# A change to a kernel

A Trainium2 kernel in raw Bass. Each change is traced through the code before it is run; then its result is given, and at the end why.

## The inputs

From the reference program:

~~~python
D_MODEL = 1024
BATCH = 1
SEQ = 512
DEPTH = 1
CHUNK = 64
GMLP_BLOCK = 128
GMLP_GROUPS = 8
GMLP_WIDTH = D_MODEL
GMLP_GROUP_WIDTH = GMLP_WIDTH // GMLP_GROUPS
HEAD_DIM = 64
N_HEADS = D_MODEL // HEAD_DIM
N_KV_HEADS = 4
WINDOW = 128
WINDOW_CHUNKS = WINDOW // CHUNK
ATTN_WIDTH = N_HEADS * HEAD_DIM
KV_WIDTH = N_KV_HEADS * HEAD_DIM
IN_SPLITS = (GMLP_WIDTH, GMLP_WIDTH, ATTN_WIDTH, KV_WIDTH, KV_WIDTH, D_MODEL, D_MODEL)
IN_WIDTH = sum(IN_SPLITS)
N_GROUPS = 4
EXPERTS_PER_GROUP = 8
N_EXPERTS = N_GROUPS * EXPERTS_PER_GROUP
TOP_K = 2
D_EXPERT = D_MODEL // 2
EPS = 1e-6
NEG_INF = -1e30
kernel_name = "hybrid_gmlp_swa_hmoe_block"
_drawn_inputs = setup_inputs
def setup_inputs(seed: int = 0) -> dict:
    key = jax.random.key(seed)
    ks = jax.random.split(key, 24)
    f32 = jnp.float32
    L = DEPTH
    def nrm(k, shape, scale):
        return jax.random.normal(k, shape, f32) * scale
    return {
        "x": nrm(ks[0], (BATCH, SEQ, D_MODEL), 1.0),
        "norm_mix_g": 1.0 + nrm(ks[1], (L, D_MODEL), 0.02),
        "w_in": nrm(ks[2], (L, D_MODEL, IN_WIDTH), D_MODEL ** -0.5),
        "gate_bias": nrm(ks[3], (L, 2 * D_MODEL), 0.1),
        "gmlp_ln_g": 1.0 + nrm(ks[4], (L, GMLP_WIDTH), 0.02),
        "gmlp_ln_b": nrm(ks[5], (L, GMLP_WIDTH), 0.02),
        "gmlp_w_s": nrm(ks[6], (L, GMLP_GROUPS, GMLP_BLOCK, GMLP_BLOCK), 0.5 * GMLP_BLOCK ** -0.5),
        "gmlp_b_s": 1.0 + nrm(ks[7], (L, GMLP_GROUPS, GMLP_BLOCK), 0.1),
        "attn_sinks": nrm(ks[8], (L, N_HEADS), 0.5),
        "w_branch_a": nrm(ks[9], (L, GMLP_WIDTH, D_MODEL), GMLP_WIDTH ** -0.5),
        "w_branch_b": nrm(ks[10], (L, ATTN_WIDTH, D_MODEL), ATTN_WIDTH ** -0.5),
        "w_out": nrm(ks[11], (L, D_MODEL, D_MODEL), D_MODEL ** -0.5),
        "norm_ffn_g": 1.0 + nrm(ks[12], (L, D_MODEL), 0.02),
        "w_router_group": nrm(ks[13], (L, D_MODEL, N_GROUPS), D_MODEL ** -0.5),
        "b_router_group": nrm(ks[14], (L, N_GROUPS), 0.01),
        "w_router_expert": nrm(ks[15], (L, D_MODEL, N_EXPERTS), D_MODEL ** -0.5),
        "b_router_expert": nrm(ks[16], (L, N_EXPERTS), 0.01),
        "w_gate": nrm(ks[17], (L, N_EXPERTS, D_MODEL, D_EXPERT), D_MODEL ** -0.5),
        "w_up": nrm(ks[18], (L, N_EXPERTS, D_MODEL, D_EXPERT), D_MODEL ** -0.5),
        "w_down": nrm(ks[19], (L, N_EXPERTS, D_EXPERT, D_MODEL), D_EXPERT ** -0.5),
        "norm_final_g": 1.0 + nrm(ks[20], (D_MODEL,), 0.02),
    }
def setup_inputs(seed=0):
    import zlib
    import numpy as np
    out = dict(_drawn_inputs(seed))
    spreads = {}
    factors = {'gmlp_ln_g': 3.913,
     'gmlp_ln_b': 4.912,
     'attn_sinks': 3.509,
     'b_router_group': 4.166,
     'b_router_expert': 3.314,
     'norm_final_g': 2.95}
    for name, (base, spread) in spreads.items():
        noise = np.random.default_rng([zlib.crc32(name.encode()), seed]).standard_normal(out[name].shape)
        drawn = base * np.exp(spread * noise) if base else spread * noise
        out[name] = __import__('jax').numpy.asarray(drawn.astype(out[name].dtype))
    for name, factor in factors.items():
        out[name] = (out[name] * factor).astype(out[name].dtype)
    return out
~~~

## The kernel

This version passes the check below. Parts that the changes do not touch are left out, as marked.

~~~python
from contextlib import ExitStack
import numpy as np
import concourse.bass as bass
from concourse import mybir
F32 = mybir.dt.float32
F32R = mybir.dt.float32r
BF16 = mybir.dt.bfloat16
I32 = mybir.dt.int32
ALU = mybir.AluOpType
ACT = mybir.ActivationFunctionType
AX = mybir.AxisListType
# ... lines 12 to 18 stand in the diff
                b_router_group, w_router_expert, b_router_expert, w_gate, w_up, w_down,
                norm_final_g, out):
    _, SEQ, D = x.shape
    TT = SEQ // P
    KT = D // P
    GROUPS = gmlp_w_s.shape[1]
    H = attn_sinks.shape[1]
    KVW = (w_in.shape[2] - 5 * D) // 2
    HD = D // H
    KVH = KVW // HD
    REP = H // KVH
    CHUNKS = SEQ // HD
    NG = w_router_group.shape[2]
    NE = w_router_expert.shape[2]
    EPG = NE // NG
    DE = w_gate.shape[3]
    FT = DE // P
    ROWS = 64
# ... lines 37 to 39 left out
    NR = NG + NE
    SCALE = float(HD) ** -0.5
    slopes = [float(np.float32(2.0 ** (-8.0 * (h + 1) / H))) for h in range(H)]
    FIXED = 4
# ... lines 44 to 51 left out
    base = -(-nc.sbuf_base // 64) * 64
    def at(name, shape, dt, kb):
        return nc.alloc_sbuf_tensor_at(name, shape, dt, offset=base + int(kb * KB))
# ... lines 55 to 77 left out
    wlo = [at(f"wlo{b}", [P, 2048], F32R, 160 + 8 * b) for b in range(2)]
    kT = [at(f"kT{side}", [P, 2, SEQ], F32, 176 + 4 * side) for side in range(2)]
# ... lines 80 to 91 stand in the diff
    hn_hi = at("hn_hi", [P, TT, KT, P], F32R, 96)
    hn_lo = at("hn_lo", [P, TT, KT, P], F32R, 112)
    hg = at("hg", [P, TT, KT, P], F32, 128)
    hgT = [at(f"hgT{j}", [P, KT, 2 * P], F32, 144 + 8 * j) for j in range(2)]
    packT = at("packT", [P, KT, 2 * P], F32, 128)
    y_hi = at("y_hi", [P, D], F32R, 136)
# ... lines 98 to 105 stand in the diff
    onehot = at("onehot", [P, TT, 2 * P], F32R, 192)
    onehotT = [at(f"onehotT{b}", [P, SEQ], F32R, kb) for b, kb in enumerate((196, 206))]
# ... lines 108 to 112 left out
    weight_b = at("weight_b", [P, 2 * P], F32, 205)
    row_iota = at("row_iota", [P, 2 * P], F32, 213)
    weight_a = at("weight_a", [P, TT, 2 * P], F32, 214)
    final_g = at("final_g", [P, D], F32, 208)
    result = at("result", [P, TT, D], F32, 32)
    taken = [0]
    def col(n):
# ... lines 120 to 130 stand in the diff
    def temp(name, shape, dt=F32):
        n = int(np.prod(shape[1:])) * (2 if dt == BF16 else 4) / KB
# ... lines 133 to 146 stand in the diff
    ov_iota = at("ov_iota", [1, NE], F32, 199.5)
    ov_cmp = at("ov_cmp", [1, OV_TILES, NE], F32, 204)
    ov_id = at("ov_id", [1, NE], F32, 199.625)
# ... lines 150 to 153 left out
    with ctx:
        bank = [ctx.enter_context(nc.psum_tensor(f"bank{i}", [P, 512], F32)) for i in range(8)]
        def sem(name):
            return ctx.enter_context(nc.semaphore(name))
        WIDE, TALL = 4, 8
# ... lines 159 to 206 left out
        vecs_loaded = sem("vecs_loaded")
        consts_loaded, late_loaded = sem("consts_loaded"), sem("late_loaded")
# ... lines 209 to 211 left out
        ident_made, iota_made, route_iotas_made = sem("ident_made"), sem("iota_made"), sem("route_iotas_made")
        vecs_psum = sem("vecs_psum")
        square_summed, vecs_ready, x_rstd_ready = sem("square_summed"), sem("vecs_ready"), sem("x_rstd_ready")
# ... lines 215 to 221 left out
        alibi_ready, scores_done, scores_read, negmax_ready = (
            sem(n) for n in ("alibi_ready", "scores_done", "scores_read", "negmax_ready"))
        exp_done, probs_ready, turned, probsT_ready = (
            sem(n) for n in ("exp_done", "probs_ready", "turned", "probsT_ready"))
        pv_done, att_ready, merged_ready, h_ready = (
            sem(n) for n in ("pv_done", "att_ready", "merged_ready", "h_ready"))
        dve_step = sem("dve_step")
# ... lines 229 to 236 stand in the diff
        row_step, onehot_ready = sem("row_step"), sem("onehot_ready")
        pack_done, pack_a, pack_b = sem("pack_done"), sem("pack_a"), sem("pack_b")
        gate_done, up_done, silu_ready, rows_ready, rows_turned, actT_ready = (
            sem(n) for n in ("gate_done", "up_done", "silu_ready", "rows_ready", "rows_turned", "actT_ready"))
        y_left, down_done, y_hi_ready, y_lo_ready = (sem(n) for n in ("y_left", "down_done", "y_hi_ready", "y_lo_ready"))
        weights_turned, row_weight_ready, onehotT_ready = (
            sem(n) for n in ("weights_turned", "row_weight_ready", "onehotT_ready"))
        spread_done, h_added = sem("spread_done"), sem("h_added")
# ... lines 245 to 251 stand in the diff
        def wait_unit_used(eng, c):
            if c < Q:
# ... lines 254 to 268 left out
        PACK_BANKS = (2, 3, 7, 4)
        SPREAD_BANKS = ((2, 3, 5, 6), (7, 0, 1, 2))
# ... lines 271 to 290 left out
        def _(sp):
# ... lines 292 to 306 left out
            for dst, src in ((ws_nat[:, :, :], gmlp_w_s[0].rearrange("g i j -> i g j")),
# ... lines 308 to 310 left out
                sp.dma_start(dst, src).then_inc(consts_loaded, 16)
            for c in range(2, UNITS - 2):
                load_unit(c)
# ... lines 314 to 319 stand in the diff
            wait_unit_used(sp, WO - 1)
            sp.wait_ge(merged_ready, KT)
            load_step(1, w_up, 0, 1)
            load_unit(UNITS - 1)
# ... lines 324 to 330 stand in the diff
                n_e, r = experts_of(i), 2 * i - FIXED
                if i < FIXED // 2:
                    chosen = [2 * i, 2 * i + 1]
                else:
                    if r == 0:
                        sp.wait_ge(ordered, 1)
                    if n_e == 4:
                        r = HEAVY + 2 * (r - HEAVY)
                    chosen = [sp.value_load(order[0:1, r + s:r + s + 1], min_val=0, max_val=NE - 1) for s in range(n_e)]
# ... lines 340 to 375 left out
            for t in (0, 2, 1, 3):
                sp.wait_ge(result_low if t < 2 else result_high, t % 2 + 1)
                sp.dma_start(out[0, t * P:(t + 1) * P, :], result[:, t, :]).then_inc(out_stored, 16)
            sp.wait_ge(out_stored, 16 * TT)
        @block.gpsimd
        def _(pool):
            pool.memset(ident[:, :], 0.0).then_inc(ident_made, 1)
            pool.wait_ge(ident_made, 1)
            pool.affine_select(out=ident[:, :], in_=ident[:, :], compare_op=ALU.not_equal, fill=1.0, base=0,
# ... lines 385 to 392 stand in the diff
                      allow_small_or_imprecise_dtypes=True).then_inc(route_iotas_made, 1)
            pool.iota(first_row[:, :], pattern=[[ROWS, NE]], base=0, channel_multiplier=0,
# ... lines 395 to 402 stand in the diff
            pool.wait_ge(h_final, 1)
            for t in range(2, TT):
                pool.tensor_tensor(result[:, t, :], h_tok[:, t, :], final_g[:, :], ALU.mult).then_inc(final_gained, 1)
# ... lines 406 to 413 stand in the diff
                    pe.wait_ge(vecs_ready, 1)
                for t in range(2):
                    pe.transpose(bank[k][:, t * P:(t + 1) * P], xn_tok[:, t, k * P:(k + 1) * P], ident[:, :])
# ... lines 417 to 555 left out
                    pe.wait_ge(gate_used, 8 + d - 1)
                    tall_tile(GB + 2 * u + 1, m, bank[2 + d % 2][:, :], attT_hi, attT_lo, dve_tile_done)
# ... lines 558 to 606 stand in the diff
                            mm = pe.matmul(bank[PACK_BANKS[c // 2]][:, (c % 2) * 2 * P:(c % 2 + 1) * 2 * P],
                                           part[:, t, c, :], onehot[:, t, :],
                                           start=(t == 0 and part is hn_hi), stop=(t == TT - 1 and part is hn_lo))
                    if c % 2 == 1:
                        mm.then_inc(pack_done, 1)
# ... lines 612 to 665 left out
            def spread(i, n, odd):
# ... lines 667 to 669 left out
                for t in range(TT):
                    if n == 1 and t == TT - 1:
                        pe.wait_ge(h_added, 8 * i + 1)
                    dst = bank[SPREAD_BANKS[n][t]][:, :]
# ... lines 674 to 688 stand in the diff
                    spread(i - 1, 0, 1 - odd)
                turn_rows(i)
# ... lines 691 to 696 stand in the diff
                    project_last_down(slots_of(i, 2), i, 8 * (i - 1) + 3)
                if odd and i < ITERS - 1:
# ... lines 699 to 717 left out
        @block.scalar
# ... lines 719 to 725 stand in the diff
            for dst, src in consts:
                act.dma_start(dst, src).then_inc(vecs_loaded, 16)
            def split_hi(c):
# ... lines 729 to 731 left out
                act.activation(whi[c % 2][:, :], raw[c % 2][:, :], ACT.Copy).then_inc(hi_split, 1)
# ... lines 733 to 776 left out
            for c in range(Q, ZU):
                start_unit(c)
                for m in range(2):
# ... lines 780 to 786 left out
                    else:
                        dst = qT[:, j, :] if j < 8 else vaT[:, j - 10, :]
# ... lines 789 to 805 left out
            for u in range(4):
                start_unit(GB + 2 * u)
                for m in range(2):
# ... lines 809 to 823 stand in the diff
                act.wait_ge(h_ready, TT * n + t + 1)
                if n or t:
# ... lines 826 to 850 stand in the diff
            act.activation(gexp[:, :, :], gexp[:, :, :], ACT.Exp).then_inc(route_exp, 1)
            act.wait_ge(route_sub, 2)
            act.activation(r4[5], r4[5], ACT.Exp).then_inc(route_exp, 1)
            def copy_pack(g):
                for c in (0, 4):
                    act.wait_ge(pack_done, 4 * g + c // 2 + 1)
# ... lines 857 to 892 left out
        def _(dve):
            steps = [0]
            def then(instruction):
                instruction.then_inc(dve_step, 1)
                steps[0] += 1
                dve.wait_ge(dve_step, steps[0])
# ... lines 899 to 943 left out
            def attention_slot(s):
# ... lines 945 to 972 left out
                if 3 <= s < STEPS + 3:
                    pair, n = step_of(s - 3)
                    dve.wait_ge(pv_done, s - 2)
                    src = bank[7][:, 0:REP * HD].rearrange("p (r q) -> p r q", q=HD)
                    hi = attT_hi[:, pair * REP:(pair + 1) * REP, n * HD:(n + 1) * HD]
                    lo = attT_lo[:, pair * REP:(pair + 1) * REP, n * HD:(n + 1) * HD]
# ... lines 979 to 987 stand in the diff
            dve.memset(root_work, 0.0).then_inc(x_rstd_ready, 1)
            for t in range(2):
                dve.tensor_scalar(xn_tok[:, t, :], x_tok[:, t, :], rstd[:, t:t + 1], None, ALU.mult).then_inc(normed_low, 1)
# ... lines 991 to 995 left out
            for c in range(ZV, Q):
# ... lines 997 to 999 left out
                if c == 1:
                    dve.wait_ge(wsT_psum, 1)
                    for g4 in range(2):
                        last = dve.tensor_copy(wsT[:, 4 * g4:4 * g4 + 4, :],
# ... lines 1004 to 1071 left out
            def add_h(n, t):
                dve.wait_ge(dve_tile_done, 16 + 4 * n + t + 1)
                part = h_tok[:, t, n * 512:(n + 1) * 512]
                dve.tensor_tensor(part, bank[t][:, :], part, ALU.add).then_inc(h_ready, 1)
            def gain_h(n, t):
                half = slice(n * 512, (n + 1) * 512)
                dve.wait_ge(h_ready, TT * n + t + 1)
                dve.tensor_tensor(hg[:, t, :, n * 64:(n + 1) * 64].rearrange("q c p -> q p c"),
                                  h_tok[:, t, half].rearrange("q (p c) -> q p c", c=KT),
                                  ffn_g[:, half].rearrange("q (p c) -> q p c", c=KT), ALU.mult).then_inc(hg_ready, 1)
            def copy_hgT(t):
# ... lines 1083 to 1091 stand in the diff
            for t in range(TT):
                add_h(0, t)
# ... lines 1094 to 1099 stand in the diff
                part = slice(2 * pair, 2 * pair + 2)
                dve.wait_ge(hsq_summed, TT + 2 * pair + 2)
                then(dve.tensor_tensor(mean_sq[:, part], half_sq[:, part],
# ... lines 1103 to 1205 stand in the diff
                                              op0=ALU.mult, op1=ALU.add))
                then(dve.tensor_tensor(sort_cmp[:, :, :], delta[:, rest].unsqueeze(1).to_broadcast([P, SORTED, SORTED]),
# ... lines 1208 to 1216 left out
            def final_rows():
# ... lines 1218 to 1222 left out
                then(dve.tensor_scalar(base_row[:, :], first_row[:, :], -2.0 * P, None, ALU.add))
                then(dve.tensor_scalar(base_row[:, rest], place[:, rest], float(LIGHT_ROWS),
# ... lines 1225 to 1230 stand in the diff
                then(dve.tensor_reduce(tiles_ov[:, :], over_end[:, :, :], AX.X, ALU.add))
                then(dve.tensor_copy(scan_a[:, :], tiles_ov[:, :]))
                src, dst, shift = scan_a, scan_b, 1
                while shift < NE:
                    dve.tensor_copy(dst[:, 0:shift], src[:, 0:shift])
                    then(dve.tensor_tensor(dst[:, shift:], src[:, shift:], src[:, 0:NE - shift], ALU.add))
                    src, dst, shift = dst, src, 2 * shift
                sums = src
                then(dve.tensor_tensor(delta[:, :], sums[:, :], tiles_ov[:, :], ALU.subtract))
# ... lines 1240 to 1250 stand in the diff
                then(dve.tensor_scalar(ov_id[:, 0:OV_TILES], ov_id[:, 0:OV_TILES], float(NE - 1), None, ALU.min))
                then(dve.tensor_copy(ov_expert[:, :], ov_id[:, 0:OV_TILES]))
                dve.tensor_copy(ov_count[:, :], sums[0:1, NE - 1:NE]).then_inc(routed, 1)
            def row_weights(i, odd):
                dve.wait_ge(weights_turned, i + 1)
                dve.tensor_reduce(row_weight[odd], bank[7][:, :], AX.X, ALU.add).then_inc(row_weight_ready, 1)
# ... lines 1257 to 1270 left out
            def add_rows(i):
                if not isinstance(i, int) or i:
                    dve.wait_ge(h_added, 8 * i)
                for n in range(2):
                    for t in range(TT):
                        dve.wait_ge(spread_done, 8 * i + TT * n + t + 1)
                        part = h_tok[:, t, n * 512:(n + 1) * 512]
                        dve.tensor_tensor(part, bank[SPREAD_BANKS[n][t]][:, :], part, ALU.add).then_inc(h_added, 1)
# ... lines 1279 to 1284 stand in the diff
                    make_onehot(i // 2 + 1)
                act_on_rows(i)
# ... lines 1287 to 1307 left out
            for t in range(2, TT):
                for n in range(2):
                    last = dve.bn_stats(ln_stats[:, t * 12 + n * 6:t * 12 + (n + 1) * 6], h_tok[:, t, n * 512:(n + 1) * 512])
# ... lines 1311 to 1342 left out
~~~

## The check

Each version is built for the chip and then run in the instruction-level simulator with its race detector on. The run must end, and the outputs must be finite and agree with the reference within bounds. A version can fail by a data race, a semaphore race, a deadlock, NaN or inf, wrong values, a read of memory that it has not written, or a refusal by the build. The simulator fills memory that was never written with NaN and refuses most reads of bytes that still belong to an earlier tile.

## Change 1, to the kernel above

~~~diff
--- before.py
+++ after.py
@@ -12,7 +12,7 @@
 P = 128
 EPS = 1e-6
 MASKED = -1e30
-FAR = 8192.0
+SPACED = 512.0
 KB = 1024
 def build_block(nc, x, norm_mix_g, w_in, gate_bias, gmlp_ln_g, gmlp_ln_b, gmlp_w_s, gmlp_b_s,
                 attn_sinks, w_branch_a, w_branch_b, w_out, norm_ffn_g, w_router_group,
@@ -80,12 +80,12 @@
     probs = [at(f"probs{b}", [P, REP, P], F32, 184 + 2 * b) for b in range(2)]
     va_even = at("va_even", [P, TT, KVW], F32, 188)
     probsT = [at(f"probsT{b}", [P, REP, P], F32, 192 + 2 * b) for b in range(2)]
-    merged = at("merged", [P, SEQ], F32, 192)
+    merged = at("merged", [P, SEQ], F32, 202)
     wsT = at("wsT", [P, GROUPS, P], F32, 198)
     alibi = at("alibi", [P, 2 * REP, P], F32, 202)
     va_odd = at("va_odd", [P, TT - 1, KVW], F32, 206)
     gbuf = [at(f"gbuf{b}", [P, SEQ], F32, 214 + 2 * b) for b in range(2)]
-    vec_rows = at("vec_rows", [3 * KT, P], F32, 214)
+    vec_rows = at("vec_rows", [4 * KT, P], F32, 214)
     ident = at("ident", [P, P], F32, 218)
     small = at("small", [P, 204], F32, 218.5)
     R = [at(f"R{u}", [P, 8 * DE], F32, kb) for u, kb in enumerate((0, 16, 32, 48, 64, 80, 144, 160))]
@@ -98,8 +98,7 @@
     y_lo = at("y_lo", [P, D], F32R, 140)
     h_tok = at("h_tok", [P, TT, D], F32, 176)
     ffn_g = at("ffn_g", [P, D], F32, 192)
-    w_router = at("w_router", [P, KT, P // 2], F32, 196)
-    logitsT = at("logitsT", [P, SEQ], F32, 214)
+    w_router = at("w_router", [P, KT, NR], F32, 196)
     squares = at("squares", [P, 512], F32, 216)
     logits = at("logits", [P, TT, NR], F32, 198)
     b_router = at("b_router", [P, NR], F32, 198.5625)
@@ -120,11 +119,12 @@
         taken[0] += n
         assert taken[0] <= 204
         return small[:, taken[0] - n:taken[0]]
-    mix_g, gate_b, sinks = col(KT), col(2 * KT), col(2 * REP)
+    mix_g, gate_b, ffn_gT, sinks = col(KT), col(2 * KT), col(KT), col(2 * REP)
     mean_sq, rstd, root_work = col(TT), col(TT), col(TT)
     ln_stats, ln_mv = col(TT * 12), col(TT * 2)
     neg_max, sink_e, denom = ([col(REP) for _ in range(2)] for _ in range(3))
-    w_first, w_second, row_first, row_second = col(TT), col(TT), col(TT), col(TT)
+    w_first, w_second, row_both = col(TT), col(TT), col(2 * TT)
+    row_first, row_second = row_both[:, 0:TT], row_both[:, TT:2 * TT]
     row_weight = [col(1) for _ in range(2)]
     half_sq = ln_stats[:, 0:2 * TT]
     room = [208.0]
@@ -133,14 +133,17 @@
         room[0] += n
         assert room[0] <= 213
         return at(name, shape, dt, room[0] - n)
-    em, sel_a, sel_b, cand, rank, beyond = (temp(f"route{i}", [P, TT, NE]) for i in range(6))
-    picked = temp("picked", [P, TT, NE], BF16)
+    em, rank, beyond = (temp(f"route{i}", [P, TT, NE]) for i in range(3))
+    sel, cand = (temp(f"route_p{i}", [P, 2, TT, NE]) for i in range(2))
+    picked = at("picked", [P, TT, NE], BF16, 205)
+    spaced_iota = at("spaced_iota", [P, 2 * P], F32, 204)
+    spaced_row = at("spaced_row", [P, NE], BF16, 198.75)
     expert_iota = temp("expert_iota", [P, NE])
     first_row = temp("first_row", [P, NE])
     tiles_ov, scan_a, scan_b, delta, count, place, base_row, cap = (temp(f"route_e{i}", [P, NE]) for i in range(8))
     route_t = temp("route_t", [P, 8 * TT])
     r4 = [route_t[:, i * TT:(i + 1) * TT] for i in range(8)]
-    gsel, gcand, gexp = (temp(n, [P, TT, NG]) for n in ("gsel", "gcand", "gexp"))
+    gcand, gexp = (temp(n, [P, TT, NG]) for n in ("gcand", "gexp"))
     earlier = at("earlier", [P, P], BF16, 199)
     all_ones = at("all_ones", [P, P], BF16, 199.25)
     over_end = at("over_end", [P, NE, MAX_OV], F32, 204)
@@ -229,8 +232,7 @@
         hsq_summed, hg_ready, hgT_psum, hgT_a, hgT_b, rstd_ready = (
             sem(n) for n in ("hsq_summed", "hg_ready", "hgT_psum", "hgT_a", "hgT_b", "rstd_ready"))
         hn_hi_ready, hn_lo_ready = sem("hn_hi_ready"), sem("hn_lo_ready")
-        logitsT_done, logitsT_ready, logits_turned = (
-            sem(n) for n in ("logitsT_done", "logitsT_ready", "logits_turned"))
+        router_scaled, logits_done = sem("router_scaled"), sem("logits_done")
         route_sub, route_exp, picked_ready, ranks_done, routed = (
             sem(n) for n in ("route_sub", "route_exp", "picked_ready", "ranks_done", "routed"))
         slot_loaded = [sem(f"slot_loaded{s}") for s in range(4)]
@@ -245,7 +247,7 @@
         ysq_summed, final_gained, out_stored = sem("ysq_summed"), sem("final_gained"), sem("out_stored")
         y_rstd_ready = sem("y_rstd_ready")
         result_low, result_high = sem("result_low"), sem("result_high")
-        router_cleared, ranks_read = sem("router_cleared"), sem("ranks_read")
+        ranks_read, first_onehot, first_weights = sem("ranks_read"), sem("first_onehot"), sem("first_weights")
         ordered, gate_half_done = sem("ordered"), sem("gate_half_done")
         last_loaded = [sem(f"last_loaded{c}") for c in range(3)]
         h_final = sem("h_final")
@@ -314,6 +316,12 @@
                 if c == GB + 3:
                     sp.wait_ge(att_ready, STEPS)
                     sp.dma_start(h_tok[:, :, :], x[0].rearrange("(t p) d -> p t d", p=P)).then_inc(x_reloaded, 16)
+                    for dst, src in ((ffn_g[:, :], norm_ffn_g[0].partition_broadcast(P)),
+                                     (w_router[:, :, 0:NG], w_router_group[0].rearrange("(c p) n -> p c n", p=P)),
+                                     (w_router[:, :, NG:NR], w_router_expert[0].rearrange("(c p) n -> p c n", p=P)),
+                                     (b_router[:, 0:NG], b_router_group[0].partition_broadcast(P)),
+                                     (b_router[:, NG:NR], b_router_expert[0].partition_broadcast(P))):
+                        sp.dma_start(dst, src).then_inc(late_loaded, 16)
             wait_unit_used(sp, WO - 2)
             load_step(0, w_gate, 0, 1)
             load_unit(UNITS - 2)
@@ -324,7 +332,7 @@
             load_step(2, w_down, 0, 1)
             sp.wait_ge(dve_tile_done, 24)
             sp.dma_start(R[7][:, :], w_gate[0, 3].rearrange("(p c) n -> p (c n)", p=P)).then_inc(slot_loaded[3], 16)
-            sp.wait_ge(logitsT_done, 2)
+            sp.wait_ge(logits_done, TT)
             sp.dma_start(R[6][:, :], w_gate[0, 2].rearrange("(p c) n -> p (c n)", p=P)).then_inc(slot_loaded[3], 16)
             DONE = (gate_done, up_done, down_done)
             for i in range(1, ITERS):
@@ -385,8 +393,6 @@
                                pattern=[[-1, P]], channel_multiplier=1).then_inc(ident_made, 1)
             pool.iota(dist_i[:, :], pattern=[[-1, P]], base=HD, channel_multiplier=1).then_inc(iota_made, 1)
             pool.wait_ge(att_ready, STEPS)
-            pool.wait_ge(merged_ready, KT)
-            pool.memset(w_router[:, :, :], 0.0).then_inc(router_cleared, 1)
             pool.iota(row_iota[:, :], pattern=[[1, 2 * P]], base=0, channel_multiplier=0,
                       allow_small_or_imprecise_dtypes=True).then_inc(route_iotas_made, 1)
             pool.iota(expert_iota[:, :], pattern=[[1, NE]], base=0, channel_multiplier=0,
@@ -395,8 +401,12 @@
                       allow_small_or_imprecise_dtypes=True).then_inc(route_iotas_made, 1)
             pool.iota(ov_iota[:, :], pattern=[[1, NE]], base=0, channel_multiplier=0,
                       allow_small_or_imprecise_dtypes=True).then_inc(route_iotas_made, 1)
+            pool.iota(spaced_iota[:, :], pattern=[[int(SPACED), FIXED], [1, ROWS]], base=0, channel_multiplier=0,
+                      allow_small_or_imprecise_dtypes=True).then_inc(route_iotas_made, 1)
+            pool.iota(spaced_row[:, :], pattern=[[int(SPACED) // P, NE]], base=0, channel_multiplier=0,
+                      allow_small_or_imprecise_dtypes=True).then_inc(route_iotas_made, 1)
             pool.memset(all_ones[:, :], 1.0).then_inc(route_iotas_made, 1)
-            pool.wait_ge(route_iotas_made, 5)
+            pool.wait_ge(route_iotas_made, 7)
             pool.affine_select(out=earlier[:, :], in_=all_ones[:, :], compare_op=ALU.is_gt, fill=0.0, base=0,
                                pattern=[[1, P]], channel_multiplier=-1).then_inc(route_iotas_made, 1)
             pool.wait_ge(late_loaded, 16 * 6)
@@ -406,8 +416,8 @@
         @block.tensor
         def _(pe):
             pe.wait_ge(ident_made, 2)
-            pe.wait_ge(vecs_loaded, 16 * 4)
-            pe.transpose(bank[7][:, 0:3 * KT], vec_rows[:, :], ident[0:3 * KT, 0:3 * KT]).then_inc(vecs_psum, 1)
+            pe.wait_ge(vecs_loaded, 16 * 5)
+            pe.transpose(bank[7][:, 0:4 * KT], vec_rows[:, :], ident[0:4 * KT, 0:4 * KT]).then_inc(vecs_psum, 1)
             pe.wait_ge(normed_low, 2)
             for k in range(KT):
                 if k == KT - 1:
@@ -558,49 +568,60 @@
             pe.wait_ge(act_tile_read, 44)
             pe.wait_ge(merged_ready, KT - 1)
             def turn_h(t):
-                pe.wait_ge(hg_ready, TT + t + 1)
+                pe.wait_ge(h_ready, TT + t + 1)
                 if t >= 2:
                     pe.wait_ge(hgT_a, t - 1)
                     pe.wait_ge(hgT_b, t - 1)
                 for c in range(KT):
                     mm = pe.transpose(bank[4 + 2 * (t % 2) + c // 4][:, (c % 4) * P:(c % 4 + 1) * P],
-                                      hg[:, t, c, :], ident[:, :])
+                                      h_tok[:, t, c * P:(c + 1) * P], ident[:, :])
                 mm.then_inc(hgT_psum, 1)
-            def route(j):
-                pe.wait_ge(hgT_a, 2 * j + 2)
-                pe.wait_ge(hgT_b, 2 * j + 2)
-                pe.wait_ge(h_ready, TT + 1 + j)
-                if j == 0:
-                    pe.wait_ge(late_loaded, 16 * 5)
+            def route(t):
+                pe.wait_ge(hgT_a, t + 1)
+                pe.wait_ge(hgT_b, t + 1)
                 for c in range(KT):
-                    mm = pe.matmul(bank[j][(c % 2) * 64:(c % 2 + 1) * 64, 0:2 * P], w_router[:, c, :], hgT[j][:, c, :],
-                                   start=(c < 2), stop=(c >= KT - 2))
-                mm.then_inc(logitsT_done, 1)
+                    mm = pe.matmul(bank[0][:, t * NR:(t + 1) * NR], hgT[t // 2][:, c, (t % 2) * P:(t % 2 + 1) * P],
+                                   w_router[:, c, :], start=(c == 0), stop=(c == KT - 1))
+                mm.then_inc(logits_done, 1)
             def turn_first_tiles():
                 for t in range(2):
                     turn_h(t)
             for c in range(WO, UNITS):
                 wide_unit(c, c % 2, mgT_hi, mgT_lo, dve_tile_done, turn_first_tiles if c == UNITS - 1 else None)
+            pe.wait_ge(router_scaled, 1)
             route(0)
             turn_h(2)
+            route(1)
             turn_h(3)
-            route(1)
-            pe.wait_ge(h_ready, 8)
+            route(2)
+            route(3)
+            pe.wait_ge(route_iotas_made, 8)
+            pe.wait_ge(picked_ready, 1)
+            pe.wait_ge(h_ready, 2 * TT)
             for t in range(TT):
-                pe.wait_ge(logitsT_ready, t // 2 + 1)
-                mm = pe.transpose(bank[2][:, t * P:(t + 1) * P], logitsT[:, t * P:(t + 1) * P], ident[:, :])
-            mm.then_inc(logits_turned, 1)
-            pe.wait_ge(picked_ready, 1)
-            pe.wait_ge(route_iotas_made, 6)
+                dst = bank[5][:, t * NE:(t + 1) * NE]
+                pe.matmul(dst, all_ones[:, :], spaced_row[:, :], start=True, stop=False)
+                for tp in range(t + 1):
+                    mm = pe.matmul(dst, earlier[:, :] if tp == t else all_ones[:, :],
+                                   picked[:, tp, :], start=False, stop=(tp == t))
             for t in range(TT):
-                for tp in range(t + 1):
-                    mm = pe.matmul(bank[3][:, t * NE:(t + 1) * NE], earlier[:, :] if tp == t else all_ones[:, :],
-                                   picked[:, tp, :], start=(tp == 0), stop=(tp == t))
-            for t in range(TT):
-                mm = pe.matmul(bank[0][:, 0:NE], all_ones[:, :], picked[:, t, :], start=(t == 0), stop=(t == TT - 1))
+                mm = pe.matmul(bank[6][:, 0:NE], all_ones[:, :], picked[:, t, :], start=(t == 0), stop=(t == TT - 1))
             mm.then_inc(ranks_done, 1)
+            def gather_first():
+                for part, ready in ((hn_hi, hn_hi_ready), (hn_lo, hn_lo_ready)):
+                    for t in range(TT):
+                        if part is hn_hi:
+                            pe.wait_ge(first_onehot, t + 1)
+                        pe.wait_ge(ready, t + 1)
+                        for c in range(KT):
+                            last = part is hn_lo and t == TT - 1
+                            mm = pe.matmul(bank[PACK_BANKS[c // 2]][:, (c % 2) * 2 * P:(c % 2 + 1) * 2 * P],
+                                           part[:, t, c, :], onehot[:, t, :], start=(part is hn_hi and t == 0 and c % 2 == 0),
+                                           stop=last, skip_group_check=True)
+                            if last and c % 2 == 1:
+                                mm.then_inc(pack_done, 1)
             def gather_rows(g):
-                pe.wait_ge(onehot_ready, g + 1)
+                pe.wait_ge(onehot_ready, g)
                 for c in range(KT):
                     for t in range(TT):
                         for part in (hn_hi, hn_lo):
@@ -674,15 +695,15 @@
                     pe.matmul(dst, onehotT[odd][:, t * P:(t + 1) * P], y_hi[:, n * 512:(n + 1) * 512], start=True, stop=False)
                     pe.matmul(dst, onehotT[odd][:, t * P:(t + 1) * P], y_lo[:, n * 512:(n + 1) * 512],
                               start=False, stop=True).then_inc(spread_done, 1)
-            pe.wait_ge(hn_lo_ready, TT)
-            pe.wait_ge(ranks_read, 1)
-            gather_rows(0)
+            gather_first()
             for i in range(ITERS):
                 odd = i % 2
                 if i >= 2:
                     pe.wait_ge(h_added, 8 * (i - 1))
                 project(slots_of(i, 0), odd, bank[0], gate_done, packed=None if odd else i + 1,
                         half_done=None if i else gate_half_done)
+                if i == 0:
+                    pe.wait_ge(first_weights, 1)
                 turn_weights(odd)
                 project(slots_of(i, 1), odd, bank[1], up_done)
                 if i:
@@ -691,6 +712,8 @@
                 if i:
                     pe.wait_ge(onehotT_ready, i + 1)
                     spread(i - 1, 1, 1 - odd)
+                if i == 0:
+                    pe.wait_ge(ranks_read, 1)
                 if i < ITERS - 1:
                     project_down(slots_of(i, 2), i, 8 * (i - 1) + 3 if i else None)
                 else:
@@ -719,7 +742,8 @@
         def _(act):
             by_side = attn_sinks[0].rearrange("(p s r) -> s p r", p=2, s=2)
             consts = [(vec_rows[0:KT, :], norm_mix_g[0].rearrange("(k p) -> k p", p=P)),
-                      (vec_rows[KT:3 * KT, :], gate_bias[0].rearrange("(k p) -> k p", p=P))]
+                      (vec_rows[KT:3 * KT, :], gate_bias[0].rearrange("(k p) -> k p", p=P)),
+                      (vec_rows[3 * KT:4 * KT, :], norm_ffn_g[0].rearrange("(k p) -> k p", p=P))]
             for side in range(2):
                 consts.append((sinks[side * HD:(side + 1) * HD, :].rearrange("q (p r) -> q p r", p=2),
                                by_side[side].partition_broadcast(HD)))
@@ -809,15 +833,6 @@
                     j = 2 * u + m
                     gate_tile(36 + j, ACT.Tanh, bias=gate_b[:, KT + j:KT + j + 1], scale=0.5)
                 start_unit(GB + 2 * u + 1)
-            act.wait_ge(merged_ready, KT)
-            late = [(ffn_g[:, :], norm_ffn_g[0].partition_broadcast(P)),
-                    (w_router[:, :, 0:NG], w_router_group[0].rearrange("(p c) n -> p c n", p=P)),
-                    (w_router[:, :, NG:NR], w_router_expert[0].rearrange("(p c) n -> p c n", p=P)),
-                    (b_router[:, 0:NG], b_router_group[0].partition_broadcast(P)),
-                    (b_router[:, NG:NR], b_router_expert[0].partition_broadcast(P))]
-            act.wait_ge(router_cleared, 1)
-            for dst, src in late:
-                act.dma_start(dst, src).then_inc(late_loaded, 16)
             for c in range(WO, UNITS):
                 start_unit(c)
             def square_h(n, t):
@@ -826,25 +841,28 @@
                     act.wait_ge(hsq_summed, TT * n + t)
                 act.activation(squares[:, :], h_tok[:, t, n * 512:(n + 1) * 512], ACT.Square, scale=float(D) ** -0.5,
                                accum_out=half_sq[:, TT * n + t:TT * n + t + 1]).then_inc(hsq_summed, 1)
-            def copy_hgT(t):
+            def copy_hgT(t, half):
                 act.wait_ge(hgT_psum, t + 1)
-                act.activation(hgT[t // 2][:, 0:4, (t % 2) * P:(t % 2 + 1) * P],
-                               bank[4 + 2 * (t % 2)][:, :].rearrange("p (c q) -> p c q", c=4), ACT.Copy).then_inc(hgT_a, 1)
+                act.activation(hgT[t // 2][:, 4 * half:4 * half + 4, (t % 2) * P:(t % 2 + 1) * P],
+                               bank[4 + 2 * (t % 2) + half][:, :].rearrange("p (c q) -> p c q", c=4),
+                               ACT.Copy).then_inc(hgT_b if half else hgT_a, 1)
             for t in range(TT):
                 square_h(0, t)
-            for t in range(TT - 1):
-                square_h(1, t)
+            square_h(1, 0)
+            square_h(1, 1)
             def scale_h(t):
                 act.wait_ge(rstd_ready, t // 2 + 1)
-                act.wait_ge(merged_ready, KT)
+                act.wait_ge(hg_ready, TT + t + 1)
                 act.activation(hn_hi[:, t, :, :], hg[:, t, :, :], ACT.Copy, scale=rstd[:, t:t + 1]).then_inc(hn_hi_ready, 1)
-            copy_hgT(0)
-            copy_hgT(1)
-            square_h(1, TT - 1)
+            copy_hgT(0, 0)
+            copy_hgT(1, 0)
+            square_h(1, 2)
             scale_h(0)
             scale_h(1)
-            copy_hgT(2)
-            copy_hgT(3)
+            square_h(1, 3)
+            copy_hgT(2, 0)
+            copy_hgT(3, 0)
+            copy_hgT(3, 1)
             scale_h(2)
             scale_h(3)
             act.wait_ge(route_sub, 1)
@@ -979,9 +997,9 @@
                     then(dve.tensor_copy(hi, src))
                     dve.tensor_tensor(lo, src, hi.bitcast(F32), ALU.subtract).then_inc(att_ready, 1)
             split_lo(0)
-            dve.wait_ge(vecs_loaded, 16 * 4)
+            dve.wait_ge(vecs_loaded, 16 * 5)
             dve.wait_ge(vecs_psum, 1)
-            dve.tensor_copy(small[:, 0:3 * KT], bank[7][:, 0:3 * KT]).then_inc(vecs_ready, 1)
+            dve.tensor_copy(small[:, 0:4 * KT], bank[7][:, 0:4 * KT]).then_inc(vecs_ready, 1)
             dve.wait_ge(vecs_ready, 1)
             dve.wait_ge(square_summed, TT)
             inverse_root(rstd, mean_sq)
@@ -1083,9 +1101,6 @@
                 dve.wait_ge(hgT_psum, t + 1)
                 dve.tensor_copy(hgT[t // 2][:, 4:8, (t % 2) * P:(t % 2 + 1) * P],
                                 bank[5 + 2 * (t % 2)][:, :].rearrange("p (c q) -> p c q", c=4)).then_inc(hgT_b, 1)
-            def copy_logitsT(j):
-                dve.wait_ge(logitsT_done, j + 1)
-                dve.tensor_copy(logitsT[:, j * 2 * P:(j + 1) * 2 * P], bank[j][:, 0:2 * P]).then_inc(logitsT_ready, 1)
             start_unit(WO)
             start_unit(WO + 1)
             dve.wait_ge(x_reloaded, 16)
@@ -1094,6 +1109,8 @@
             start_unit(WO + 2)
             dve.wait_ge(lo_split, UNITS)
             dve.wait_ge(late_loaded, 16 * 5)
+            dve.tensor_tensor(w_router[:, :, :], w_router[:, :, :], ffn_gT.unsqueeze(2).to_broadcast([P, KT, NR]),
+                              ALU.mult).then_inc(router_scaled, 1)
             for t in range(TT):
                 gain_h(0, t)
             def norm_h(pair):
@@ -1103,103 +1120,118 @@
                                        half_sq[:, TT + 2 * pair:TT + 2 * pair + 2], ALU.add))
                 inverse_root(rstd[:, part], mean_sq[:, part])
                 dve.memset(root_work, 0.0).then_inc(rstd_ready, 1)
-            for t in range(TT):
-                if t == 2:
-                    norm_h(0)
-                if t == TT - 1:
-                    copy_hgT(0)
-                    copy_hgT(1)
-                add_h(1, t)
-                gain_h(1, t)
-            copy_logitsT(0)
+            add_h(1, 0)
+            gain_h(1, 0)
+            add_h(1, 1)
+            gain_h(1, 1)
+            norm_h(0)
+            add_h(1, 2)
+            copy_hgT(0)
+            copy_hgT(1)
+            gain_h(1, 2)
+            add_h(1, 3)
+            gain_h(1, 3)
             copy_hgT(2)
-            copy_hgT(3)
             norm_h(1)
-            copy_logitsT(1)
             def low_h(t):
                 dve.wait_ge(hn_hi_ready, t + 1)
                 dve.scalar_tensor_tensor(out=hn_lo[:, t, :, :], in0=hg[:, t, :, :], scalar=rstd[:, t:t + 1],
                                          in1=hn_hi[:, t, :, :].bitcast(F32), op0=ALU.mult,
                                          op1=ALU.subtract).then_inc(hn_lo_ready, 1)
             low_h(0)
-            low_h(1)
             def wide_t(a, n):
                 return a.unsqueeze(2).to_broadcast([P, TT, n])
             def wide_e(a, n=NE):
                 return a[:, 0:n].unsqueeze(1).to_broadcast([P, TT, n])
-            dve.wait_ge(logits_turned, 1)
-            two_parts = bank[2][:, :].rearrange("p (t s n) -> p t s n", t=TT, s=2)
-            then(dve.tensor_copy(logits[:, :, :], two_parts[:, :, 0, 0:NR]))
-            then(dve.tensor_tensor(logits[:, :, :], logits[:, :, :], two_parts[:, :, 1, 0:NR], ALU.add))
-            then(dve.tensor_tensor(logits[:, :, :], logits[:, :, :], wide_t(rstd, NR), ALU.mult))
+            dve.wait_ge(logits_done, TT)
+            dve.wait_ge(late_loaded, 16 * 5)
+            then(dve.tensor_tensor(logits[:, :, :], bank[0][:, 0:TT * NR].rearrange("p (t n) -> p t n", t=TT),
+                                   wide_t(rstd, NR), ALU.mult))
             then(dve.tensor_tensor(logits[:, :, :], logits[:, :, :], wide_e(b_router, NR), ALU.add))
-            dve.wait_ge(route_iotas_made, 6)
+            dve.wait_ge(route_iotas_made, 8)
             glog, elog = logits[:, :, 0:NG], logits[:, :, NG:NR]
             gmax, best, p_group, v1, v2, gap = r4[:6]
-            def first_of(values, top, chosen, work, n):
+            sel_a, sel_b = sel[:, 0, :, :], sel[:, 1, :, :]
+            work = cand[:, 0, :, :]
+            def first_of(values, top, chosen, work, n, op=ALU.is_equal):
                 then(dve.tensor_tensor(work, values, wide_t(top, n), ALU.is_equal))
                 then(dve.scalar_tensor_tensor(out=work, in0=work, scalar=-64.0, in1=wide_e(expert_iota, n),
                                               op0=ALU.mult, op1=ALU.add))
                 then(dve.tensor_reduce(best, work, AX.X, ALU.min))
-                then(dve.tensor_tensor(chosen, work, wide_t(best, n), ALU.is_equal))
+                then(dve.tensor_tensor(chosen, work, wide_t(best, n), op))
             then(dve.tensor_reduce(gmax, glog, AX.X, ALU.max))
             dve.tensor_tensor(gexp[:, :, :], glog, wide_t(gmax, NG), ALU.subtract).then_inc(route_sub, 1)
-            first_of(glog, gmax, gsel[:, :, :], gcand[:, :, :], NG)
-            then(dve.tensor_scalar(gcand[:, :, :], gsel[:, :, :], -1.0, -MASKED, ALU.add, ALU.mult))
-            then(dve.tensor_tensor(em[:, :, :].rearrange("p t (g e) -> p t g e", g=NG),
-                                   elog.rearrange("p t (g e) -> p t g e", g=NG),
-                                   gcand[:, :, :].unsqueeze(3).to_broadcast([P, TT, NG, EPG]), ALU.add))
+            first_of(glog, gmax, gcand[:, :, :], gcand[:, :, :], NG, ALU.is_gt)
+            then(dve.scalar_tensor_tensor(out=em[:, :, :].rearrange("p t (g e) -> p t g e", g=NG),
+                                          in0=gcand[:, :, :].unsqueeze(3).to_broadcast([P, TT, NG, EPG]), scalar=MASKED,
+                                          in1=elog.rearrange("p t (g e) -> p t g e", g=NG), op0=ALU.mult, op1=ALU.add))
             then(dve.tensor_reduce(v1, em[:, :, :], AX.X, ALU.max))
-            first_of(em[:, :, :], v1, sel_a[:, :, :], cand[:, :, :], NE)
-            then(dve.scalar_tensor_tensor(out=em[:, :, :], in0=sel_a[:, :, :], scalar=2 * MASKED, in1=em[:, :, :],
+            first_of(em[:, :, :], v1, sel_a, work, NE)
+            then(dve.scalar_tensor_tensor(out=em[:, :, :], in0=sel_a, scalar=2 * MASKED, in1=em[:, :, :],
                                           op0=ALU.mult, op1=ALU.add))
             then(dve.tensor_reduce(v2, em[:, :, :], AX.X, ALU.max))
             dve.tensor_tensor(gap, v2, v1, ALU.subtract).then_inc(route_sub, 1)
-            first_of(em[:, :, :], v2, sel_b[:, :, :], cand[:, :, :], NE)
-            dve.tensor_tensor(picked[:, :, :], sel_a[:, :, :], sel_b[:, :, :], ALU.add).then_inc(picked_ready, 1)
-            dve.wait_ge(route_exp, 2)
-            dve.tensor_scalar(v1, gap, 1.0, None, ALU.add)
-            then(dve.tensor_reduce(p_group, gexp[:, :, :], AX.X, ALU.add))
-            then(dve.tensor_tensor(v1, v1, p_group, ALU.mult))
-            then(dve.reciprocal(w_first, v1))
-            dve.tensor_tensor(w_second, gap, w_first, ALU.mult)
-            low_h(2)
-            low_h(3)
+            first_of(em[:, :, :], v2, sel_b, work, NE)
+            dve.tensor_tensor(picked[:, :, :], sel_a, sel_b, ALU.add).then_inc(picked_ready, 1)
+            def pick_rows(values):
+                then(dve.tensor_tensor(cand[:, :, :, :], sel[:, :, :, :],
+                                       values.unsqueeze(1).to_broadcast([P, 2, TT, NE]), ALU.mult))
+                then(dve.tensor_reduce(row_both.rearrange("p (k t) -> p k t", k=2), cand[:, :, :, :], AX.X, ALU.add))
             dve.wait_ge(ranks_done, 1)
-            ranks = bank[3][:, 0:TT * NE].rearrange("p (t e) -> p t e", t=TT)
-            dve.tensor_copy(rank[:, :, :], ranks)
-            dve.tensor_scalar(beyond[:, :, :], ranks, float(ROWS), None, ALU.is_ge)
-            then(dve.tensor_tensor(em[:, :, :], ranks, wide_e(first_row), ALU.add))
-            then(dve.tensor_copy(count[:, :], bank[0][:, 0:NE]))
-            dve.scalar_tensor_tensor(out=em[:, :, :], in0=beyond[:, :, :], scalar=FAR, in1=em[:, :, :],
-                                     op0=ALU.mult, op1=ALU.add).then_inc(ranks_read, 1)
-            dve.wait_ge(ranks_read, 1)
-            def pick_rows():
-                for chosen, rows in ((sel_a, row_first), (sel_b, row_second)):
-                    then(dve.tensor_tensor(cand[:, :, :], chosen[:, :, :], em[:, :, :], ALU.mult))
-                    then(dve.tensor_reduce(rows, cand[:, :, :], AX.X, ALU.add))
-            pick_rows()
-            def make_onehot(g):
+            ranks = bank[5][:, 0:TT * NE].rearrange("p (t e) -> p t e", t=TT)
+            pick_rows(ranks)
+            def first_rows(t):
+                dve.tensor_scalar(onehot[:, t, :], spaced_iota[:, :], row_first[:, t:t + 1], None,
+                                  ALU.is_equal).then_inc(row_step, 1)
+            def second_rows(t):
+                dve.wait_ge(row_step, t + 1)
+                dve.scalar_tensor_tensor(out=onehot[:, t, :], in0=spaced_iota[:, :], scalar=row_second[:, t:t + 1],
+                                         in1=onehot[:, t, :].bitcast(F32), op0=ALU.is_equal,
+                                         op1=ALU.add).then_inc(first_onehot, 1)
+            first_rows(0)
+            first_rows(1)
+            second_rows(0)
+            first_rows(2)
+            second_rows(1)
+            first_rows(3)
+            second_rows(2)
+            second_rows(3)
+            for t in range(1, TT):
+                low_h(t)
+            def first_group_weights():
+                dve.wait_ge(route_exp, 2)
+                dve.tensor_scalar(v1, gap, 1.0, None, ALU.add)
+                then(dve.tensor_reduce(p_group, gexp[:, :, :], AX.X, ALU.add))
+                then(dve.tensor_tensor(v1, v1, p_group, ALU.mult))
+                then(dve.reciprocal(w_first, v1))
+                then(dve.tensor_tensor(w_second, gap, w_first, ALU.mult))
+                make_weights(spaced_iota, 4)
+                dve.memset(root_work, 0.0).then_inc(first_weights, 1)
+                then(dve.tensor_copy(rank[:, :, :], ranks))
+                dve.tensor_copy(count[:, :], bank[6][:, 0:NE]).then_inc(ranks_read, 1)
+                dve.wait_ge(ranks_read, 1)
+            def make_weights(numbers, made):
                 for t in range(TT):
-                    dve.tensor_scalar(weight_a[:, t, :], row_iota[:, :], row_first[:, t:t + 1], w_first[:, t:t + 1],
+                    dve.tensor_scalar(weight_a[:, t, :], numbers[:, :], row_first[:, t:t + 1], w_first[:, t:t + 1],
                                       ALU.is_equal, ALU.mult).then_inc(row_step, 1)
                     if t:
-                        dve.wait_ge(row_step, 13 * g + 3 * t)
-                    dve.tensor_scalar(weight_b[:, :], row_iota[:, :], row_second[:, t:t + 1], w_second[:, t:t + 1],
+                        dve.wait_ge(row_step, made + 3 * t)
+                    dve.tensor_scalar(weight_b[:, :], numbers[:, :], row_second[:, t:t + 1], w_second[:, t:t + 1],
                                       ALU.is_equal, ALU.mult).then_inc(row_step, 1)
-                    dve.wait_ge(row_step, 13 * g + 3 * t + 2)
+                    dve.wait_ge(row_step, made + 3 * t + 2)
                     dve.tensor_tensor(weight_a[:, t, :], weight_a[:, t, :], weight_b[:, :], ALU.add).then_inc(row_step, 1)
-                dve.wait_ge(row_step, 13 * g + 12)
+                dve.wait_ge(row_step, made + 12)
+            def make_onehot(g):
+                make_weights(row_iota, 13 * g + 3)
                 dve.tensor_scalar(onehot[:, :, :], weight_a[:, :, :], 0.0, None, ALU.is_gt).then_inc(onehot_ready, 1)
                 dve.tensor_scalar(row_first, row_first, -2.0 * P, None, ALU.add)
                 dve.tensor_scalar(row_second, row_second, -2.0 * P, None, ALU.add).then_inc(row_step, 1)
-                dve.wait_ge(row_step, 13 * g + 13)
+                dve.wait_ge(row_step, 13 * g + 16)
             def copy_pack(g):
                 for c in (2, 6):
                     dve.wait_ge(pack_done, 4 * g + c // 2 + 1)
                     dve.tensor_copy(packT[:, c:c + 2, :], bank[PACK_BANKS[c // 2]][:, :].rearrange("p (c q) -> p c q", c=2)
                                     ).then_inc(pack_b, 1)
-            make_onehot(0)
             def sort_experts():
                 rest = slice(FIXED, NE)
                 then(dve.scalar_tensor_tensor(out=delta[:, :], in0=count[:, :], scalar=float(NE), in1=expert_iota[:, :],
@@ -1225,6 +1257,10 @@
                                        float(HEAVY * (ROWS - LIGHT_ROWS)), ALU.mult, ALU.add))
                 then(dve.tensor_scalar(delta[:, rest], place[:, rest], float(ROWS), None, ALU.mult))
                 then(dve.tensor_tensor(base_row[:, rest], base_row[:, rest], delta[:, rest], ALU.min))
+                then(dve.tensor_scalar(scan_b[:, :], expert_iota[:, :], SPACED, None, ALU.mult))
+                then(dve.tensor_tensor(scan_a[:, :], scan_b[:, :], cap[:, :], ALU.add))
+                then(dve.tensor_tensor(beyond[:, :, :], rank[:, :, :], wide_e(scan_a), ALU.is_ge))
+                then(dve.tensor_tensor(rank[:, :, :], rank[:, :, :], wide_e(scan_b), ALU.subtract))
                 then(dve.tensor_tensor(count[:, :], count[:, :], cap[:, :], ALU.subtract))
                 then(dve.tensor_tensor(over_end[:, :, :], count[:, :].unsqueeze(2).to_broadcast([P, NE, MAX_OV]),
                                        first_row[:, 0:MAX_OV].unsqueeze(1).to_broadcast([P, NE, MAX_OV]), ALU.is_gt))
@@ -1240,11 +1276,10 @@
                 then(dve.tensor_scalar(delta[:, :], delta[:, :], float(ROWS), float(OV_ROW - 2 * P), ALU.mult, ALU.add))
                 then(dve.tensor_tensor(delta[:, :], delta[:, :], base_row[:, :], ALU.subtract))
                 then(dve.tensor_tensor(delta[:, :], delta[:, :], cap[:, :], ALU.subtract))
-                then(dve.tensor_tensor(beyond[:, :, :], rank[:, :, :], wide_e(cap), ALU.is_ge))
                 then(dve.tensor_tensor(beyond[:, :, :], beyond[:, :, :], wide_e(delta), ALU.mult))
                 then(dve.tensor_tensor(em[:, :, :], rank[:, :, :], wide_e(base_row), ALU.add))
                 then(dve.tensor_tensor(em[:, :, :], em[:, :, :], beyond[:, :, :], ALU.add))
-                pick_rows()
+                pick_rows(em[:, :, :])
                 then(dve.tensor_tensor(ov_cmp[:, :, :], sums[0:1, :].unsqueeze(1).to_broadcast([1, OV_TILES, NE]),
                                        ov_iota[:, 0:OV_TILES].unsqueeze(2).to_broadcast([1, OV_TILES, NE]), ALU.is_le))
                 then(dve.tensor_reduce(ov_id[:, 0:OV_TILES], ov_cmp[:, :, :], AX.X, ALU.add))
@@ -1279,6 +1314,7 @@
             copy_pack(0)
             for i in range(ITERS):
                 if i == 0:
+                    first_group_weights()
                     sort_experts()
                 row_weights(i, i % 2)
                 if i % 2 and i < ITERS - 1:
~~~

### Trace

1. Hunks in order.
- FAR becomes SPACED = 512.
- `merged` moves 192→202. `vec_rows` grows to 32 rows. `w_router` shrinks to [P,8,36]. `logitsT` goes.
- `ffn_gT` and `row_both` are columns of `small`.
- Temps: `sel`, `cand` get a leading 2; `picked` goes to 205, `spaced_iota` to 204, `spaced_row` to 198.75.
- Semaphores: out go `logitsT_*`, `logits_turned`, `router_cleared`; in come `router_scaled`, `logits_done`, `first_onehot`, `first_weights`.
- SP issues the late loads and its wait becomes `logits_done`. Pool loses its `merged_ready` wait and gains two iotas.
- PE: transposes of `h_tok`, `route(t)` into bank 0, ranks in bank 5, counts in bank 6, `gather_first`, two new waits.
- ACT: fifth const load, `copy_hgT(t, half)`, reordered squares.
- DVE: router scaling, new order of add, gain and copy, new routing arithmetic, `first_group_weights`, `make_weights(numbers, made)`.

2. Temps in bytes, from 208 KiB: `em`, `rank`, `beyond` 3×512 = 1536; `sel`, `cand` 2×1024 = 2048; `expert_iota`, `first_row` 256; eight [P,32] arrays 1024; `route_t` 128; `gcand`, `gexp` 128. The sum is 5120, exactly 213. The assert `room[0] <= 213` holds, the sixteenths being exact. Visible columns of `small`: 40+12+56+24+16+2 = 150 of 204.

3. Vector columns: `mix_g, gate_b, ffn_gT` are columns 0–31; `vec_rows` rows 0–7, 8–23, 24–31 match. There are five constant loads, and PE and DVE wait `16 * 5`. Sinks sit at 32–39, outside `small[:, 0:4 * KT]`. Consistent.

4. Overlap of the moved tiles: `merged` 202–204 lies in `alibi` 202–206. Its old place lay under `probsT`, whose last read in a step comes after that step's scores, so the old order should cover `alibi`; those lines are left out. Late loads land at 192–197.125 and 198.5625 after `sp.wait_ge(att_ready, STEPS)`. `b_router`, `spaced_row`, `all_ones` lie in `wsT` 198–202; the last `wsT` read is in left-out lines and stays open. `picked` at 205 lies under `weight_b`, first written after `ranks_done`, when PE has read it. `over_end` at 204 is written after `make_weights(spaced_iota, 4)` on the same engine. `spaced_row` ends at 198.8125, clear of `earlier` at 199.

5. Pool counts: row, expert, first_row, ov, spaced_iota, spaced_row, all_ones make 7; `affine_select` makes 8. Both consumers wait 8. Good.

6. Router layout: weights load as `(c p) n -> p c n`, `h_tok[:, t, c * P:(c + 1) * P]` is transposed, and `ffn_gT[p, c]` is the gain at c·128+p. The product agrees, and `rstd` is applied afterwards. `router_scaled` is incremented after DVE waits 80 on `late_loaded`, and PE waits on it.

7. `route` reads `hgT[t // 2][:, c, ...]` for all eight c, halves 0–3 and 4–7. Who writes them, and what does PE wait on? `pe.wait_ge(hgT_a, t + 1)` and `pe.wait_ge(hgT_b, t + 1)`. On ACT, `.then_inc(hgT_b if half else hgT_a, 1)`: calls (0,0), (1,0), (2,0), (3,0) add to `hgT_a`, and `copy_hgT(3, 1)` adds to `hgT_b`. DVE calls `copy_hgT(0)`, `(1)`, `(2)`, each adding to `hgT_b`. So `hgT_b` has two incrementing engines: DVE for tiles 0, 1, 2, ACT for 3.

8. Are they ordered? PE runs route(0), turn_h(2), route(1), turn_h(3), route(2), route(3). route(0) needs b≥1; turn_h(2) needs a, b≥1; route(1) needs b≥2. Only DVE's copies 0 and 1 can supply these, because ACT's (3,1) waits `hgT_psum` ≥ 4, which turn_h(3) gives. turn_h(3) waits `h_ready` ≥ 8 and a, b≥2, not 3. After it, `hgT_psum` = 4 and ACT may run (3,1).

DVE's tile 2 copy waits only `hgT_psum` ≥ 3 and follows `add_h(1, 3)` and `gain_h(1, 3)`. `h_ready` 8 comes from `add_h(1, 3)`, before that copy. ACT's (3,1) follows `square_h(1, 3)`, `copy_hgT(2, 0)` and `copy_hgT(3, 0)`, none of which waits on DVE's tile 2 copy; `scale_h(1)` needs only `hg_ready` 6 and `rstd_ready` 1. So nothing orders DVE's third increment against ACT's.

9. Consequence at `route(2)`: the wait `hgT_b >= 3`, with the count at 2, can be met by DVE (tile 2) or by ACT (tile 3). If ACT is first, PE reads `hgT[1][:, 4:8, 0:P]` while DVE has not written it. The Trainium skill's overview says the engines run in parallel and synchronize only through semaphores, so likely timing (DVE probably earlier) gives no order. `hgT_a` does not help: its third increment covers bank 4's half only. route(3)'s wait for 4 takes all increments and is sound, but it comes after route(2)'s reads.

10. Remaining places, PSUM. Bank 0: `turn_h(0)` waits `h_ready` 5, after `add_h(1, 0)` has read it. Its four groups use columns 0–143; each `start` clears bits, not data, as the PSUM page states, and earlier groups are finished. Bank 5's four groups likewise; `all_ones` times `spaced_row` gives 128·4e = 512e, exact. Bank 5's and 6's readers finished before route(3)'s waits passed. `gather_first` starts only at even c of a bank; the odd c find clear bits and overwrite. Banks 2 and 3 are free after `h_ready` 8. `project_down` follows `ranks_read`.

11. Counts: `first_rows` gives `row_step` 4; `make_weights(., 4)` ends at 16; group 1 starts from 13+3 = 16 and ends at 29 = 13+16. `onehot_ready` falls by one, matched by `gather_rows` waiting g. `ALU.is_gt` in the group pick yields 1 for every group but the first maximum, and ×MASKED masks those. DVE's `norm_h(0)` needs `hsq_summed` 6, given by `square_h(1, 1)` before any ACT copy; no cycle is seen.

12. Weighing: arithmetic, sizes and counts hold in the printed lines; the `wsT` overlap cannot be decided. The definite fault is `hgT_b`, incremented by two unordered engines while PE waits for the intermediate value 3. It exists whichever copy happens to land first, since the wait is ambiguous in itself. The forecast is a semaphore race reported at `route(2)`; a data race on `hgT[1]` is the alternative report of the same fault.

Verdict before the run: it fails with a semaphore race (chance of passing: 8 in 100).

### Result

The version failed with a semaphore race.

~~~text
SemaphoreRace: Activation (I-6104) increments semaphore 154:hgT_b from 3 to 4 and is not ordered after PE (I-3298)'s wait for it >= 3, which can be met by DVE (I-7142) (incremented it to 3) and also by this update: on hardware the wait may pass after either.
~~~

## Trying a fix

Steps 7 to 9 found this fault. PE I-3298 is the `hgT_b` wait for 3 in `route(2)`, DVE I-7142 the increment from `copy_hgT(2)`, and Activation I-6104 the one from `copy_hgT(3, 1)`. The repair must order ACT's increment after DVE's third; a wait on ACT adds no semaphore.

~~~diff
--- before.py
+++ after.py
@@ -844,4 +844,6 @@
             def copy_hgT(t, half):
                 act.wait_ge(hgT_psum, t + 1)
+                if half:
+                    act.wait_ge(hgT_b, t)
                 act.activation(hgT[t // 2][:, 4 * half:4 * half + 4, (t % 2) * P:(t % 2 + 1) * P],
                                bank[4 + 2 * (t % 2) + half][:, :].rearrange("p (c q) -> p c q", c=4),
~~~

ACT now adds the fourth `hgT_b` only after DVE's three, so each of PE's intermediate waits can count only DVE's copies. The new wait closes no cycle in the printed lines: DVE reaches `copy_hgT(2)` on squares that ACT issues earlier, and `norm_h(1)` needs `square_h(1, 3)`, also earlier. Space and counts stay the same. The remaining risk is a hidden second fault, such as the earlier writes into `wsT`, whose readers are left out. Chance of passing: 77 in 100.

The patched version passed the check.

The run confirms that the patched version passes the check; it was not run on a chip. The patch cures the fault: `act.wait_ge(hgT_b, t)` holds ACT's fourth increment until DVE's three have landed. It gives up a possible overlap, since ACT's copy of tile 3's upper half can no longer run before or beside DVE's tile 2 copy. The try's "must" is too strict: an increment ordered after PE's wait would also be safe, and `route(2)` could instead wait for 4, since `turn_h(3)`, which lets ACT's copy go ahead, comes before it on PE. Neither way was run.

## Why change 1 failed

The rule, which the message states, is that a wait must not be satisfiable by an unordered alternative increment. An uncounted increment is safe if it comes after the wait, or after the increments that the wait counted. Before the change, only DVE's copies raised `hgT_b` in the printed lines, in order.

A chip could be harmed: if ACT came first, PE could read `hgT[1][:, 4:8, 0:P]` before DVE wrote it. That order is not run.

The trace in hindsight. Steps 7 to 9 decided it, following the two incrementing engines to the wait for 3. The recount agrees: 5120 bytes of temps per partition, 150 visible columns, eight route increments, `row_step` 16 and 29. Step 4's `alibi` and `wsT` overlaps rested on left-out lines; the patched version has the same placements and the check found no race there, which settles them for the simulator only. The data race that step 12 names as an alternative report did not come first; the semaphore race did.

To carry over. When a change moves one of a semaphore's increments to another engine, list every incrementing engine and check whether an intermediate wait can be met by an increment that is ordered neither after that wait nor after the increments it counted; a wait for the full total is safe where the smaller one is not.
